# A change to a kernel

A Trainium2 kernel in raw Bass. Each change is traced through the code before it is run; then its result is given, and at the end why.

## The inputs

From the reference program:

~~~python
D_MODEL = 1024
BATCH = 1
SEQ = 1024
DEPTH = 1
GLA_HEADS = 4
GLA_DK = 64
GLA_DV = 128
GLA_QK_WIDTH = GLA_HEADS * GLA_DK
GLA_WIDTH = GLA_HEADS * GLA_DV
GATE_RANK = 16
GATE_NORMALIZER = 16.0
CHUNK = 64
CONV_WIDTH = D_MODEL // 2
CONV_GROUPS = 8
CONV_K = 3
MIX_WIDTH = GLA_WIDTH + CONV_WIDTH
D_FF = int(math.ceil(8 * D_MODEL / 3 / 256) * 256)
NORM_EPS = 1e-6
COL_Q = GLA_QK_WIDTH
COL_K = GLA_QK_WIDTH
COL_V = GLA_WIDTH
COL_G = GLA_WIDTH
COL_A = GATE_RANK
COL_CB = CONV_WIDTH
COL_CC = CONV_WIDTH
COL_CH = CONV_WIDTH
IN_COLS = COL_Q + COL_K + COL_V + COL_G + COL_A + COL_CB + COL_CC + COL_CH
CHUNK_2 = 128
A_WIDTH = D_MODEL
A_GROUPS = 8
A_GROUP_DIM = A_WIDTH // A_GROUPS
N_HEADS = 16
HEAD_DIM = 64
B_WIDTH = N_HEADS * HEAD_DIM
DILATED_PATTERNS = ((128, 1), (512, 4), (2048, 16))
BLOCK = 128
N_BRANCHES = 2
EPS = 1e-6
NEG_INF = -1e30
IN_COLS_2 = 3 * A_WIDTH + 4 * B_WIDTH + N_BRANCHES * D_MODEL
_drawn_inputs = setup_inputs
def setup_inputs(seed=0):
    out = dict(first_inputs(seed))
    for name, value in second_inputs(seed + 1).items():
        if name != "x":
            out[name + "_2"] = value
    return out
def setup_inputs(seed=0):
    import zlib
    import numpy as np
    out = dict(_drawn_inputs(seed))
    spreads = {}
    factors = {'b_gate': 8.0,
     'gla_norm_g': 6.447,
     'norm2_g': 4.673,
     'norm_f_g': 2.711,
     'b_s_2': 8.289,
     'g_v_2': 24.472}
    for name, (base, spread) in spreads.items():
        noise = np.random.default_rng([zlib.crc32(name.encode()), seed]).standard_normal(out[name].shape)
        drawn = base * np.exp(spread * noise) if base else spread * noise
        out[name] = __import__('jax').numpy.asarray(drawn.astype(out[name].dtype))
    for name, factor in factors.items():
        out[name] = (out[name] * factor).astype(out[name].dtype)
    return out
~~~

## The kernel

This version passes the check below. Parts that the changes do not touch are left out, as marked.

~~~python
import concourse.bass as bass
from concourse import mybir
from contextlib import ExitStack
import numpy as np
P = 128
D = 1024
S = 1024
KT = D // P
HALF = 512
EPS = 1e-6
GLA_HEADS, DK, DV, CHUNK, RANK = 4, 64, 128, 64, 16
NCH = S // CHUNK
NBLK = S // P
D_FF = 2816
HEADS, DH = 16, 64
PAIRS = HEADS // 2
U_A = 0
U_Q, U_K, U_V, U_G = 1, 3, 5, 9
U_CONV = 13
U_OUT = 25
FFN = [(33, 8, 49), (57, 8, 73), (81, 6, 93)]
U_AV = 101
U_QKV = 109
U_AU = 133
U_ATT = 141
U_PA, U_PB, U_WO = 173, 181, 189
UNITS = 197
V_G1, V_BG, V_GN, V_CW, V_G2, V_GF, V_H2, V_GV, V_FIN, V_SL = 0, 8, 10, 11, 23, 31, 39, 47, 55, 63
# ... lines 29 to 32 left out
    def plus(self, n):
        return Unit(self.c + n, self.reg, self.a)
# ... lines 35 to 37 left out
    def count(self, n=0):
        return self.c + n if self.reg is None else self.reg * self.a + (self.c + n)
# ... lines 40 to 45 left out
    def count(self, per, k):
        k += per * self.off
        return k if self.reg is None else self.reg * per + k
    def unit(self, m):
        c = U_ATT + 4 * self.off + m
        return Unit(c) if self.reg is None else Unit(c, self.reg, 4)
# ... lines 52 to 68 left out
ACT_STEPS = [
    "O p0 k p1 w p2 p3 e0 p4 e1 a p5 e2 p6 e3 d p7",
    "v0 v1 O e0 w p0 e1 p1 a e2 p2 d e3 p3 q",
# ... lines 72 to 85 stand in the diff
AT_KV = (10, 11)
AT_SCORES = (12, 14, 16, 18)
# ... lines 88 to 93 stand in the diff
    ALU = mybir.AluOpType
    ACT = mybir.ActivationFunctionType
    ctx = ExitStack()
    with ctx:
        at = {}
        top = (nc.sbuf_base + 63) // 64 * 64
        def place(name, cols, dt=f32, offset=None, rows=P):
            nonlocal top
            shape = [rows] + (list(cols) if isinstance(cols, (list, tuple)) else [cols])
            size = 4 * int(np.prod(shape[1:]))
            if offset is None:
                offset, top = top, top + (size + 63) // 64 * 64
            at[name] = offset
            return nc.alloc_sbuf_tensor_at(name, shape, dt, offset=offset)
        XH = place("x_hi", [KT, S], f32r)
        XL = place("x_lo", [KT, S], f32r)
        WR = place("w_raw", [2, KT, P])
        WH = place("w_hi", [2, KT, P], f32r)
        WL = place("w_lo", [2, KT, P], f32r)
        VEC = place("vectors", VECS)
        IDN = place("identity", P)
        ONES = place("ones", P)
        R = place("rstd", S)
        GG = place("gain_product", KT)
        DEC = place("chunk_decay", [2, NCH])
        STAT = place("softmax_stats", [4, 4])
        WGU = place("gate_up_w", 2 * P, rows=RANK)
        XR = place("residual", [KT, S])
        WK = place("work", [20, S])
        wk, xr = at["work"], at["residual"]
        TMP = 16
        MH = place("m_hi", [8, S], f32r, wk)
        ML = place("m_lo", [8, S], f32r, wk + 8 * 4 * S)
        VTOK = place("gla_v_tokens", [NBLK, GLA_HEADS * DV], f32, xr)
        KS = place("gla_k_s", [2, S], f32, xr + 4 * 4096)
        SC = place("gla_scores", [2, NBLK, P], f32, xr + 4 * 4096)
        KTOK = place("gla_k_tokens", [NBLK, GLA_HEADS * DK], f32, xr + 6 * 4096)
        ST = place("gla_states", [2, NCH, DV], f32, wk + U_V * 4096)
        ZE, ZZ, ZB = ([WK[:, c + j] for j in range(2)] for c in (13, 15, 17))
        RESET, GSQ, GT = WK[:, 19], WK[:, 18], WK[:, 19]
        MIXED = [XR[:, 6], XR[:, 7], WK[:, U_V], WK[:, U_V + 1], WK[:, 13], WK[:, 14], WK[:, 15], WK[:, 19]]
        Q2 = place("att_q", S, f32, xr)
        K2 = place("att_k", S, f32, xr + 4096)
        VT = place("att_v", S, f32, xr + 8192)
        QS = place("att_q_split", S, f32r, xr + 12288)
# ... lines 139 to 156 stand in the diff
        PD = psum("dense", [P, 2, S])
        PA = psum("aux", [P, 4, HALF])
# ... lines 159 to 161 left out
        d_ya, d_yb = dram("kept_ya", KT), dram("kept_yb", KT)
        d_ga, d_gb = dram("kept_ga", KT), dram("kept_gb", KT)
        def sem(name):
            return ctx.enter_context(nc.semaphore(name))
        x_in = [sem(f"x_in{k}") for k in range(KT)]
        vec_in, tab_in, gat_in = sem("vec_in"), sem("tab_in"), sem("gat_in")
        consts = sem("consts")
        w_raw = [sem("w_raw0"), sem("w_raw1")]
        w_hi, w_lo, mm_done, evac = sem("w_hi"), sem("w_lo"), sem("mm_done"), sem("evac")
        xh, x_ready = sem("xh"), sem("x_ready")
        sq, acc, ss, rr, rs = sem("sq"), sem("acc"), sem("ss"), sem("rr"), sem("rs")
        xr_scaled = sem("xr_scaled")
        cv, conv_out = sem("dve_step"), sem("conv_out")
        s_t, m_t, mh, m_ready = sem("silu_done"), sem("m_t"), sem("mh"), sem("m_ready")
        z_mm, z_abs, z_add, ga, gd = sem("z_mm"), sem("z_abs"), sem("z_add"), sem("gla_act"), sem("gla_dve")
# ... lines 177 to 179 left out
        g_silu, g_out = sem("g_silu"), sem("g_out")
        av_t, av_g, avn, v_tp, v_tc, mix_mm, mixed = (sem(n) for n in
            ("av_t", "av_g", "avn", "v_tp", "v_tc", "mix_mm", "mixed"))
        w_sel = sem("w_sel")
        sp_x, sp_mx, sp_t = sem("sp_x"), sem("sp_mx"), [sem("sp_t0"), sem("sp_t1")]
        au_g, mx_upd = sem("au_g"), sem("mx_upd")
        q_in, k_in, v_in, mx_in = sem("q_in"), sem("k_in"), sem("v_in"), sem("mx_in")
        q_hi, k_hi, q_lo, k_lo, bias = sem("q_hi"), sem("k_hi"), sem("q_lo"), sem("k_lo"), sem("bias")
        vt_tp, v_hi, v_lo = sem("vt_tp"), sem("v_hi"), sem("v_lo")
        s_ready, ttr, ex, rl, pn = sem("s_ready"), sem("ttr"), sem("ex"), sem("rl"), sem("pn")
        t_ready, ph, pl, pv, o_half, yh = (sem(n) for n in ("t_ready", "ph", "pl", "pv", "o_half", "yh"))
        g_act, ya_up, yb_up = sem("gate_act"), sem("ya_up"), sem("yb_up")
# ... lines 192 to 197 stand in the diff
        def vec(c, n=1):
            return VEC[:, c:c + n]
# ... lines 200 to 206 stand in the diff
            stage(first, 0, head=False)
            stage(first, 1, before=(first, 0))
            with engine.Fori(0, PAIRS - 1) as j:
                now, following = Pair(0, j), Pair(1, j)
                stage(now, 2, before=(now, 1), done=(now, 0))
                stage(now, 3, before=(now, 2), done=(now, 1))
                stage(following, 0, before=(now, 3), done=(now, 2))
                stage(following, 1, before=(following, 0), done=(now, 3))
            stage(final, 2, before=(final, 1), done=(final, 0))
            stage(final, 3, before=(final, 2), done=(final, 1), head=False)
        @block.sync
        def _(sp):
# ... lines 219 to 223 left out
            def loads(c, n):
                if n >= 2:
                    with sp.Fori(0, n // 2) as i:
                        load(Unit(c, i, 2))
                        load(Unit(c + 1, i, 2))
                if n % 2:
                    load(Unit(c + n - 1))
            sp.dma_start(VEC[:], vecs).then_inc(vec_in, 16)
            for k in range(KT):
                sp.dma_start(XR[:, k], xT[k]).then_inc(x_in[k], 16)
                if k < 2:
                    load(Unit(k))
            sp.dma_start(WGU[:], gate_up).then_inc(tab_in, 16)
# ... lines 237 to 259 stand in the diff
                    sp.wait_ge(k_lo, 2 * j + h)
                for t, sm, c in ((Q2, q_in, 0), (K2, k_in, 1)):
                    src = d_qkv[3 * j + c, h * DH:(h + 1) * DH, :]
                    sp.dma_start(t[0:DH], src).then_inc(sm, 16)
                    sp.dma_start(t[DH:P], src).then_inc(sm, 16)
            def load_v(j, first):
                if not first:
                    sp.wait_ge(vt_tp, 2 * j)
                sp.dma_start(VT[:], d_qkv[3 * j + 2]).then_inc(v_in, 16)
# ... lines 269 to 276 stand in the diff
                load(Unit(U_ATT + 2, j, 4))
                load(Unit(U_ATT + 3, j, 4))
# ... lines 279 to 281 left out
                load(Unit(U_ATT + 4, j, 4))
                load(Unit(U_ATT + 5, j, 4))
# ... lines 284 to 289 stand in the diff
                nonlocal n
                if n >= 2:
                    sp.wait_ge(*used[n - 2])
# ... lines 293 to 303 stand in the diff
            for k in range(KT):
                fetch(d_yb[k], m_ready, 22 + k + 1)
# ... lines 306 to 319 left out
        def _(pool):
            def split(u):
                pool.wait_ge(w_hi, u.count(1))
                pool.tensor_tensor(WL[:, u.slot], WR[:, u.slot], WH[:, u.slot].bitcast(f32),
                                   ALU.subtract).then_inc(w_lo, 1)
            def splits(c, n):
                if n >= 2:
                    with pool.Fori(0, n // 2) as i:
                        split(Unit(c, i, 2))
                        split(Unit(c + 1, i, 2))
                if n % 2:
                    split(Unit(c + n - 1))
# ... lines 332 to 349 left out
            splits(U_OUT + 2, U_AV + 4 - U_OUT - 2)
            pool.wait_ge(gat_in, 32)
# ... lines 352 to 358 stand in the diff
                pe.wait_ge(w_hi, u.count(1))
                pe.wait_ge(w_lo, u.count(1))
                if u.c >= 2:
                    pe.wait_ge(evac, u.count(-1))
                for t in range(2):
                    dst = PD[:, u.slot, t * HALF:(t + 1) * HALF]
                    for k in range(nk):
# ... lines 366 to 374 stand in the diff
                            between(t * nk + k)
            def units(c, n, **kw):
                if n >= 2:
                    with pe.Fori(0, n // 2) as i:
                        unit(Unit(c, i, 2), **kw)
                        unit(Unit(c + 1, i, 2), **kw)
                if n % 2:
                    unit(Unit(c + n - 1), **kw)
            def column_sums(count, src, bank=0):
                pe.wait_ge(acc, count)
                for t in range(2):
                    last = pe.matmul(PA[:, bank + t], ONES[:], src[:, t * HALF:(t + 1) * HALF],
                                     start=True, stop=True)
                last.then_inc(ss, 1)
# ... lines 389 to 459 left out
            for u in range(1, U_OUT):
# ... lines 461 to 468 left out
                    norm_sums(AT_NORM.index(u))
                if u in AT_SCORES:
# ... lines 471 to 491 stand in the diff
            units(U_QKV + 2, 4)
            def gating_transposes(g):
                pe.wait_ge(avn, g + 1)
                if g:
                    pe.wait_ge(v_tc, 2 * g)
                for b in range(NBLK):
                    last = pe.transpose(PA[:, b // 4, b % 4 * P:(b % 4 + 1) * P],
# ... lines 499 to 509 stand in the diff
                for b in range(NBLK):
                    last = pe.matmul(PA[:, 2 + b // 4, b % 4 * P:(b % 4 + 1) * P],
# ... lines 512 to 518 stand in the diff
                    pe.wait_ge(v_in, pair.count(16, 16))
                for b in range(4):
                    last = pe.transpose(PA[:, q, b * P:(b + 1) * P],
                                        VT[:, (4 * q + b) * P:(4 * q + b + 1) * P], IDN[:])
                last.then_inc(vt_tp, 1)
# ... lines 524 to 563 left out
            def stage(pair, m, before=None, **have):
                def between(g):
                    for kind, n in steps(PE_STEPS[m % 2][g], before=bool(before), first=m == 0):
# ... lines 567 to 570 left out
                        elif kind == "o":
                            weigh_v(*before, n)
                        else:
# ... lines 574 to 582 stand in the diff
            unit(Unit(U_WO), ready=(x_ready, 40))
            units(U_WO + 1, 7)
            column_sums(SQ_END + 8, WK[:, 0])
        @block.scalar
        def _(act):
            def split(u):
                if u.reg is None and u.c >= UNITS:
                    return
                act.wait_ge(w_raw[u.slot], u.turn(16, 1))
                if u.c >= 2:
                    act.wait_ge(mm_done, u.count(-1))
                act.copy(WH[:, u.slot], WR[:, u.slot]).then_inc(w_hi, 1)
            def splits(c, n):
                if n >= 2:
                    with act.Fori(0, n // 2) as i:
                        split(Unit(c, i, 2))
                        split(Unit(c + 1, i, 2))
                if n % 2:
                    split(Unit(c + n - 1))
# ... lines 602 to 617 left out
            for u in range(1, U_OUT):
# ... lines 619 to 655 left out
                if u in AT_O:
                    h = AT_O.index(u)
                    act.wait_ge(o_mm, h + 1)
                    act.copy(MIXED[h], one(PA[:, 2:4])).then_inc(o_cp, 1)
                    act.wait_ge(o_cp, h + 1)
# ... lines 661 to 685 stand in the diff
                    split(u.plus(2))
                    act.wait_ge(evac, u.count(1))
                    act.activation(WK[:, TMP + 1], WK[:, TMP], ACT.Silu).then_inc(s_t, 1)
                    split(u.plus(3))
                    act.wait_ge(m_t, i + (8 * n + 1))
                    act.copy(MH[:, i], WK[:, TMP + 3]).then_inc(mh, 1)
                if n < 2:
                    splits(down + 2, 8)
                else:
# ... lines 695 to 705 stand in the diff
            for k in range(KT):
                split(Unit(U_AV + k + 2))
                act.wait_ge(evac, U_AV + k + 1)
# ... lines 709 to 713 left out
            def keep(u, t):
                act.wait_ge(evac, u.count(1))
                act.dma_start(d_qkv[u.count(-U_QKV)], WK[:, 12 + t]).then_inc(sp_t[t], 16)
            def keeps(c, n):
                with act.Fori(0, n // 2) as i:
                    for s in range(2):
                        u = Unit(c + s, i, 2)
                        split(u.plus(2))
                        keep(u, s)
# ... lines 723 to 725 left out
            for g in range(KT):
                if g >= 2:
                    act.wait_ge(mix_mm, g - 1)
# ... lines 729 to 735 stand in the diff
                split(u.plus(2))
                act.wait_ge(evac, u.count(1))
# ... lines 738 to 749 stand in the diff
                act.wait_ge(ttr, pair.count(24, steps_before(m) + (b + 1) * (sb + 1)))
# ... lines 751 to 753 left out
            def p_hi(pair, m, k):
                base, sb = steps_before(m), m % 2
                lo = max(0, k - 4 * sb) * P
                bank = k % 2 if sb else 1
                act.wait_ge(t_ready, pair.count(24, base + k + 1))
                if k >= 2:
                    act.wait_ge(pv, pair.count(24, base + k - 1))
                act.copy(PH[:, k % 2, lo:HALF], PA[:, bank, lo:HALF]).then_inc(ph, 1)
            def o_part(pair, m):
                act.wait_ge(pv, pair.count(24, steps_before(m) + 4 + 4 * (m % 2)))
                act.copy(OT[0:DH], PA[DH:P, 3]).then_inc(o_half, 1)
            def gate(pair, m):
# ... lines 766 to 768 left out
                dst = (WK[:, 14], SBG[:], GAB[:, 0], GAB[:, 1])[m]
                act.wait_ge(evac, u.count(1))
                act.activation(dst, WK[:, 12 + u.slot], ACT.Tanh, scale=0.5).then_inc(g_act, 1)
            def store(pair, m):
                if m == 0:
                    act.wait_ge(ya_up, pair.count(1, 1))
                    act.dma_start(d_ya[pair.index()], MXL[:]).then_inc(sp_ya, 16)
                elif m >= 2:
                    act.wait_ge(g_act, pair.count(4, m + 1))
                    act.dma_start((d_ga, d_gb)[m - 2][pair.index()], GAB[:, m - 2]).then_inc(sp_t[m - 2], 16)
            def store_y(pair):
# ... lines 780 to 785 stand in the diff
                    elif kind == "p":
                        p_hi(*before, n)
# ... lines 788 to 801 left out
                    elif kind == "v" and m == 1:
                        if n == 0 and done:
                            act.wait_ge(pv, pair.count(24, 0))
# ... lines 805 to 829 stand in the diff
                if k == 0:
# ... lines 831 to 837 stand in the diff
                act.wait_ge(m1, k + 1)
                hi_part(k, XR[:, k], 0.5)
# ... lines 840 to 848 left out
        def _(dve):
            def lo_part(k, src, n, scale=None, H=XH, L=XL, made=xh, ready=x_ready):
                dve.wait_ge(made, n)
                if scale is None:
                    dve.tensor_tensor(L[:, k], src, H[:, k].bitcast(f32), ALU.subtract).then_inc(ready, 1)
                else:
                    dve.scalar_tensor_tensor(L[:, k], src, scale, H[:, k].bitcast(f32),
                                             ALU.mult, ALU.subtract).then_inc(ready, 1)
# ... lines 857 to 876 left out
            def scaled(u, dst):
                dve.wait_ge(mm_done, u.count(1))
                return dve.tensor_tensor(dst, PD[:, u.slot], R[:], ALU.mult).then_inc(evac, 1)
# ... lines 880 to 948 left out
            for u in range(U_OUT):
# ... lines 950 to 968 left out
                else:
                    O = MIXED[4 + c]
# ... lines 971 to 979 left out
                if u in AT_SCORES:
# ... lines 981 to 999 stand in the diff
                    scaled(u, WK[:, TMP])
                    scaled(u.plus(1), WK[:, TMP + 2])
                    dve.wait_ge(evac, u.count(2))
                    dve.wait_ge(s_t, i + (8 * n + 1))
                    dve.tensor_tensor(WK[:, TMP + 3], WK[:, TMP + 1], WK[:, TMP + 2], ALU.mult).then_inc(m_t, 1)
                    dve.wait_ge(mh, i + (8 * n + 1))
                    dve.tensor_tensor(ML[:, i], WK[:, TMP + 3], MH[:, i].bitcast(f32), ALU.subtract
                                      ).then_inc(m_ready, 1)
# ... lines 1008 to 1013 stand in the diff
                            dst = WK[:, TMP + 2 + t]
                            if k == 0:
                                dve.tensor_copy(dst, WK[:, TMP + t]).then_inc(acc, 1)
# ... lines 1017 to 1026 stand in the diff
            dve.wait_ge(rr, 3)
            chain(dve.scalar_tensor_tensor(V_, one(PA[:, 2:4]), 1.0 / D, U_, ALU.mult, ALU.mult))
            chain(dve.tensor_scalar(V_, V_, EPS, None, ALU.add))
            chain(dve.reciprocal(V_, V_))
            dve.tensor_tensor(V_, V_, U_, ALU.mult).then_inc(rr, 1)
# ... lines 1032 to 1039 left out
            def keep(u, first=False):
                if not first:
                    dve.wait_ge(sp_t[u.slot ^ 1], (u.plus(-U_QKV)).turn(16, 0))
                scaled(u, WK[:, 12 + (u.slot ^ 1)])
# ... lines 1044 to 1050 left out
            dve.wait_ge(rs, 5)
            for g in range(KT):
# ... lines 1053 to 1075 stand in the diff
            def head_q(pair, h):
                dve.wait_ge(q_hi, pair.count(2, h + 1))
                dve.scalar_tensor_tensor(QS[DH:P], Q2[DH:P], DH ** -0.5, QS[DH:P].bitcast(f32),
                                         ALU.mult, ALU.subtract).then_inc(q_lo, 1)
# ... lines 1080 to 1085 stand in the diff
                b, c = i - 4 * sb, c0 // HALF
                bank = 0 if sb and n % 2 else 2
# ... lines 1088 to 1107 left out
            def p_lo(pair, m, k):
                base, sb = steps_before(m), m % 2
                lo = max(0, k - 4 * sb) * P
                bank = k % 2 if sb else 1
                dve.wait_ge(ph, pair.count(24, base + k + 1))
                dve.tensor_tensor(PL[:, k % 2, lo:HALF], PA[:, bank, lo:HALF],
                                  PH[:, k % 2, lo:HALF].bitcast(f32), ALU.subtract).then_inc(pl, 1)
            def o_out(pair, m):
                h, sb = m // 2, m % 2
                dve.wait_ge(o_half, pair.count(4, m + 1))
                if m == 0:
# ... lines 1119 to 1140 stand in the diff
                    elif kind == "n":
                        normed(pair, m, n)
                    elif kind == "l":
# ... lines 1144 to 1152 stand in the diff
                        head_q(*after(pair, m))
                    elif kind == "k":
                        head_k(pair, m // 2)
                    elif kind == "z":
                        u = before[0].unit(before[1])
                        if before[1] >= 2:
                            dve.wait_ge(g_act, before[0].count(4, before[1] - 1))
# ... lines 1160 to 1162 left out
                    elif kind == "v" and m == 1:
                        dve.wait_ge(v_hi, pair.count(2, n + 1))
                        blk = VHL[:, :, 4 * n:4 * n + 4].rearrange("p h b d -> p b h d")
# ... lines 1166 to 1192 stand in the diff
                dve.scalar_tensor_tensor(XR[:, k], src, 1.0, PD[:, u.slot], ALU.add, ALU.mult
                                         ).then_inc(evac, 1)
            for k in range(KT):
                u = Unit(U_PB + k)
                src = loaded(LD_GB + k)
                dve.wait_ge(mm_done, u.c + 1)
# ... lines 1199 to 1252 left out
    count = sum(((d % r == 0) & (d <= w)).astype(np.float64) for w, r in ((128, 1), (512, 4), (2048, 16)))
    count = count * (d >= 0)
    logm = np.where(count > 0, np.log(np.maximum(count, 1)), -1e30).astype(np.float32)
    dist = np.where(count > 0, d, 0).astype(np.float32)
# ... lines 1257 to 1270 left out
~~~

## The check

Each version is built for the chip and then run in the instruction-level simulator with its race detector on. The run must end, and the outputs must be finite and agree with the reference within bounds. A version can fail by a data race, a semaphore race, a deadlock, NaN or inf, wrong values, a read of memory that it has not written, or a refusal by the build. The simulator fills memory that was never written with NaN and refuses most reads of bytes that still belong to an earlier tile.

## Change 1, to the kernel above

~~~diff
--- before.py
+++ after.py
@@ -72,14 +72,15 @@
 ]
 DVE_STEPS = [
     "O l0 k l1 z l2 r0 l3 r1 n0 l4 r2 n1 l5 r3 n2 l6 m n3 l7",
-    "v0 r0 v1 O r1 r2 z n0 l0 y r3 r4 n1 l1 r5 m r6 r7 n2 l2 b n3 l3 q",
+    "v0 r0 v1 O r1 r2 z n0 l0 r3 r4 n1 l1 r5 m r6 r7 n2 l2 b n3 l3 q",
 ]
-PE_REST = "t0 t1 o0 t2 o1 t3 o2 t4 o3 t5 o4 t6 o5 t7 o6 o7"
+PE_REST = "t0 t1/o0 t2/o1 t3/o2 t4/o3 t5/o4 t6/o5 t7/o6/o7///////".split("/")
+REST = "O X0 p0 p1 X1 X2 p2 X3 p3 X4 p4 X5 p5 X6 p6 X7 p7"
 def steps(text, before=True, done=True, head=True, first=True):
     for x in text.split():
         kind, n = x[0], int(x[1:] or 0)
-        if not ((kind in "topwlzamd" and not before) or (kind in "Oy" and not done)
-                or (kind in "bqk" and not head) or (kind in "vy" and not first)):
+        if not ((kind in "topwlzamd" and not before) or (kind == "O" and not done)
+                or (kind in "bqk" and not head) or (kind == "v" and not first)):
             yield kind, n
 AT_Z = 2
 AT_TURN = {5: (0, 1), 6: (2, 3, 4, 5), 7: (6, 7), 8: (8, 9), 9: (10, 11)}
@@ -88,6 +89,7 @@
 AT_O = (13, 15, 17, 19)
 AT_NORM = (14, 16, 18, 20)
 AT_SILU = 12
+AT_SPLIT = {21: (0, 1, 2), 22: (3, 4), 23: (5, 6), 24: (7,)}
 GD_ALL = 14
 def two_blocks(nc, xT, weights, vecs, gate_up, mix_w, mix_b, dist, logm, ident, out):
     f32, f32r = mybir.dt.float32, mybir.dt.float32r
@@ -139,18 +141,21 @@
         KH = place("att_k_hi", S, f32r, xr + 16384)
         KL = place("att_k_lo", S, f32r, xr + 20480)
         VHL = place("att_v_split", [2, NBLK, P], f32r, xr + 24576)
-        DIST = place("distances", S, f32, wk)
-        LOGM = place("log_counts", S, f32, wk + 4096)
-        BH = place("att_bias", S, f32, wk + 8192)
-        PH = place("att_p_hi", [2, HALF], f32r, wk + 12288)
-        PL = place("att_p_lo", [2, HALF], f32r, wk + 16384)
-        Y = place("att_y", S, f32, wk + 20480)
-        MXL = place("att_mixed", S, f32, wk + 24576)
-        SBG = place("att_b_gate", S, f32, wk + 28672)
-        GAB = place("att_gates", [2, S], f32, wk + 32768)
+        PB1 = place("att_p_late", [4, S], f32, wk)
+        PB0 = place("att_p_early", [4, HALF], f32, wk + 10 * 4096)
+        PH = place("att_p_hi", [2, HALF], f32r, wk + 4 * 4096)
+        PL = place("att_p_lo", [2, HALF], f32r, wk + 5 * 4096)
+        Y = place("att_y", S, f32, wk + 6 * 4096)
+        MXL = place("att_mixed", S, f32, wk + 7 * 4096)
+        DIST = place("distances", S, f32, wk + 8 * 4096)
+        LOGM = place("log_counts", S, f32, wk + 9 * 4096)
         OT = place("att_o_half", HALF, f32, wk + 15 * 4096)
-        PB1 = place("att_p_late", [4, S], f32, wk + TMP * 4096)
-        PB0 = place("att_p_early", [4, HALF], f32, wk + 40960)
+        BH = place("att_bias", S, f32, wk + TMP * 4096)
+        SBG = place("att_b_gate", S, f32, wk + 17 * 4096)
+        GAB = place("att_gates", [2, S], f32, wk + 18 * 4096)
+        WKR = place("work_split", [20, S], f32r, wk)
+        MIX_H = [WKR[:, t] for t in (9, 10, 11, 12, 2, 3, 4, 7)]
+        MIX_L = [WKR[:, t] for t in (0, 1, U_V, U_V + 1, 13, 14, 15, 19)]
         PBS = [PB0, PB1]
         def psum(name, shape):
             return ctx.enter_context(nc.psum_tensor(name, shape, f32))
@@ -192,6 +197,7 @@
         gated = sem("gated")
         sp_ya = sem("sp_ya")
         ld = [sem("ld0"), sem("ld1")]
+        a_in = [sem(f"y_a_in{t}") for t in range(3)]
         m1 = sem("merged")
         fin, outs = sem("fin"), sem("outs")
         turns = sem("turns")
@@ -200,7 +206,7 @@
         def one(t):
             return t.rearrange("p a n -> p (a n)")
         SQ_NORM2, SQ_F, SQ_V, SQ_END = 8, 16, 32, 40
-        LD_YA, LD_YB, LD_GB, LD_X = 0, 8, 24, 32
+        LD_YB, LD_GB, LD_X = 0, 16, 24
         block = ctx.enter_context(nc.Block())
         def all_stages(engine, stage):
             first, final = Pair(0), Pair(PAIRS - 1)
@@ -237,23 +243,14 @@
             sp.dma_start(IDN[:], ident).then_inc(tab_in, 16)
             loads(2, 22)
             sp.wait_ge(o_mm, GLA_HEADS)
-            for k in range(6):
+            for k in range(KT):
+                if k >= 6:
+                    sp.wait_ge(x_ready, 8 + k - 6 + 1)
                 sp.dma_start(XR[:, k], xT[k]).then_inc(x_in[k], 16)
-            loads(24, 4)
-            for k in (6, 7):
-                sp.wait_ge(x_ready, 8 + k - 6 + 1)
-                sp.dma_start(XR[:, k], xT[k]).then_inc(x_in[k], 16)
-            loads(28, U_AV + 4 - 28)
+            loads(24, U_AV + 4 - 24)
             sp.dma_start(WK[:, 10], mix_w).then_inc(gat_in, 16)
             sp.dma_start(WK[:, 11], mix_b).then_inc(gat_in, 16)
-            loads(U_AV + 4, U_ATT + 2 - U_AV - 4)
-            sp.wait_ge(sp_x, 16 * KT)
-            sp.wait_ge(sp_mx, 16 * KT)
-            for t in range(2):
-                sp.wait_ge(sp_t[t], 16 * 12)
-            sp.wait_ge(mm_done, U_ATT)
-            sp.dma_start(DIST[:], dist).then_inc(tab_in, 16)
-            sp.dma_start(LOGM[:], logm).then_inc(tab_in, 16)
+            loads(U_AV + 4, U_AU + 2 - U_AV - 4)
             def load_qk(j, h, first):
                 if not first:
                     sp.wait_ge(q_lo, 2 * j + h)
@@ -269,8 +266,16 @@
             def load_mixed(j):
                 sp.wait_ge(sp_ya, 16 * j + 16)
                 sp.dma_start(MXL[:], d_mix[j + 1]).then_inc(mx_in, 16)
+            sp.wait_ge(mix_mm, KT)
+            sp.dma_start(DIST[:], dist).then_inc(tab_in, 16)
+            sp.dma_start(LOGM[:], logm).then_inc(tab_in, 16)
+            sp.wait_ge(sp_x, 16 * KT)
+            for t in range(2):
+                sp.wait_ge(sp_t[t], 16 * 12)
             load_qk(0, 0, True)
             load_v(0, True)
+            loads(U_AU + 2, 8)
+            sp.wait_ge(sp_mx, 16 * KT)
             sp.dma_start(MXL[:], d_mix[0]).then_inc(mx_in, 16)
             with sp.Fori(0, PAIRS - 1) as j:
                 load_qk(j, 1, False)
@@ -284,6 +289,14 @@
             load_qk(PAIRS - 1, 1, False)
             for m in range(4):
                 load(Unit(U_ATT + 4 * (PAIRS - 1) + 2 + m))
+            sp.wait_ge(sp_ya, 16 * KT)
+            sp.wait_ge(q_lo, HEADS)
+            sp.wait_ge(k_lo, HEADS)
+            sp.wait_ge(vt_tp, 2 * PAIRS)
+            for k in range(KT):
+                if k >= 3:
+                    sp.wait_ge(x_ready, 32 + k - 3 + 1)
+                sp.dma_start(XR[:, k % 3], d_ya[k]).then_inc(a_in[k % 3], 16)
             n = 0
             used = []
             def fetch(src, by, count):
@@ -293,11 +306,6 @@
                 used.append((by, count))
                 sp.dma_start(WK[:, TMP + n % 2], src).then_inc(ld[n % 2], 16)
                 n += 1
-            sp.wait_ge(sp_ya, 16 * KT)
-            sp.wait_ge(mm_done, U_PA)
-            sp.wait_ge(yh, 4 * PAIRS)
-            for k in range(KT):
-                fetch(d_ya[k], x_ready, 32 + k + 1)
             sp.wait_ge(sp_x, 16 * 2 * KT)
             for t in range(2):
                 sp.wait_ge(sp_t[t], 16 * (12 + KT))
@@ -352,7 +360,24 @@
             w3 = WK[:, 10].rearrange("p (g t) -> p g t", t=P)
             pool.affine_select(out=w3, in_=w3, compare_op=ALU.is_ge, fill=0.0, base=0,
                                pattern=[[0, KT], [1, P]], channel_multiplier=-1).then_inc(w_sel, 1)
-            splits(U_AV + 4, UNITS - U_AV - 4)
+            splits(U_AV + 4, U_ATT + 2 - U_AV - 4)
+            def stage(pair, m, before=None, done=None, head=True):
+                if m == 1 and done:
+                    gate_y(done[0])
+                if before:
+                    split(pair.unit(m).plus(1))
+                if m == 1:
+                    pool.wait_ge(gated, pair.count(2, 1))
+                    pool.wait_ge(mx_in, pair.count(16, 16))
+                    pool.tensor_tensor(MXL[:], MXL[:], WK[:, 14], ALU.mult).then_inc(ya_up, 1)
+            def gate_y(pair):
+                pool.wait_ge(yh, pair.count(4, 4))
+                pool.wait_ge(gated, pair.count(2, 2))
+                pool.tensor_tensor(Y[:], Y[:], SBG[:], ALU.mult).then_inc(yb_up, 1)
+            all_stages(pool, stage)
+            split(Unit(U_PA + 1))
+            gate_y(Pair(PAIRS - 1))
+            splits(U_PA + 2, UNITS - U_PA - 2)
         @block.tensor
         def _(pe):
             def unit(u, H=XH, L=XL, nk=KT, ready=None, between=None):
@@ -366,9 +391,10 @@
                         if ready and t == 0:
                             pe.wait_ge(ready[0], ready[1] + k + 1)
                         tok = slice(t * HALF, (t + 1) * HALF)
-                        pe.matmul(dst, WH[:, u.slot, k], H[:, k, tok], start=(k == 0), stop=False)
-                        pe.matmul(dst, WH[:, u.slot, k], L[:, k, tok], start=False, stop=False)
-                        last = pe.matmul(dst, WL[:, u.slot, k], H[:, k, tok], start=False, stop=(k == nk - 1))
+                        hi, lo = (H[k][:, tok], L[k][:, tok]) if isinstance(H, list) else (H[:, k, tok], L[:, k, tok])
+                        pe.matmul(dst, WH[:, u.slot, k], hi, start=(k == 0), stop=False)
+                        pe.matmul(dst, WH[:, u.slot, k], lo, start=False, stop=False)
+                        last = pe.matmul(dst, WL[:, u.slot, k], hi, start=False, stop=(k == nk - 1))
                         if t == 1 and k == nk - 1:
                             last.then_inc(mm_done, 1)
                         if between:
@@ -471,21 +497,23 @@
                     scores(AT_SCORES.index(u))
                 if u in AT_O:
                     outputs(AT_O.index(u))
-            unit(Unit(U_OUT), ready=(x_ready, 8))
-            units(U_OUT + 1, 7)
+            unit(Unit(U_OUT), H=MIX_H, L=MIX_L, ready=(x_ready, 8))
+            units(U_OUT + 1, 7, H=MIX_H, L=MIX_L)
             for n, (first, tiles, down) in enumerate(FFN):
                 if n == 0:
-                    unit(Unit(first), ready=(x_ready, 16))
-                    column_sums(16, WK[:, TMP + 2])
+                    unit(Unit(first), ready=(x_ready, 16),
+                         between=lambda g: column_sums(16, WK[:, TMP + 2]) if g == 8 else None)
                     unit(Unit(first + 1))
                     units(first + 2, 2 * tiles - 2)
                 else:
                     units(first, 2 * tiles)
                 unit(Unit(down), H=MH, L=ML, nk=tiles, ready=(m_ready, 8 * n))
                 units(down + 1, 7, H=MH, L=ML, nk=tiles)
-            unit(Unit(U_AV), ready=(x_ready, 24))
-            column_sums(31, WK[:, TMP + 2])
-            column_sums(32, WK[:, TMP + 3], 2)
+            def both_sums(g):
+                if g == 8:
+                    column_sums(31, WK[:, TMP + 2])
+                    column_sums(32, WK[:, TMP + 3], 2)
+            unit(Unit(U_AV), ready=(x_ready, 24), between=both_sums)
             units(U_AV + 1, 7)
             units(U_QKV, 2)
             column_sums(SQ_V + 8, WK[:, TMP + 2])
@@ -499,11 +527,7 @@
                                         WK[:, g, b * P:(b + 1) * P], IDN[:])
                     if b % 4 == 3:
                         last.then_inc(v_tp, 1)
-            pe.wait_ge(w_sel, 1)
-            gating_transposes(0)
-            for g in range(KT):
-                if g + 1 < KT:
-                    gating_transposes(g + 1)
+            def mixing(g):
                 pe.wait_ge(v_tc, 2 * g + 2)
                 if g:
                     pe.wait_ge(mixed, g)
@@ -512,7 +536,12 @@
                                      WK[:, 8 + g % 2, b * P:(b + 1) * P], WK[:, 10, g * P:(g + 1) * P],
                                      start=True, stop=True)
                 last.then_inc(mix_mm, 1)
-            units(U_QKV + 6, 18)
+            pe.wait_ge(w_sel, 1)
+            for g in range(KT):
+                gating_transposes(g)
+                unit(Unit(U_QKV + 6 + g))
+                mixing(g)
+            units(U_QKV + 6 + KT, 18 - KT)
             units(U_AU, 8)
             def v_transposes(pair, q):
                 if q == 0:
@@ -574,9 +603,10 @@
                             v_transposes(pair, n)
                 unit(pair.unit(m), between=between)
             all_stages(pe, stage)
-            for kind, k in steps(PE_REST):
-                (turn_p if kind == "t" else weigh_v)(Pair(PAIRS - 1), 3, k)
-            unit(Unit(U_PA), ready=(x_ready, 32))
+            def rest(g):
+                for kind, k in steps(PE_REST[g]):
+                    (turn_p if kind == "t" else weigh_v)(Pair(PAIRS - 1), 3, k)
+            unit(Unit(U_PA), ready=(x_ready, 32), between=rest)
             units(U_PA + 1, 7)
             unit(Unit(U_PB), H=MH, L=ML, ready=(m_ready, 22))
             units(U_PB + 1, 7, H=MH, L=ML)
@@ -661,25 +691,25 @@
                     if h:
                         act.wait_ge(o_ss, h)
                     act.activation(GSQ, MIXED[h], ACT.Square).then_inc(o_sq, 1)
+                for k in AT_SPLIT.get(u, ()):
+                    if k < 4:
+                        act.wait_ge(g_out, k + 1)
+                    else:
+                        act.wait_ge(conv_out, k - 3)
+                    act.copy(MIX_H[k], MIXED[k]).then_inc(xh, 1)
             def hi_part(k, src, scale=None):
                 if scale is None:
                     act.copy(XH[:, k], src).then_inc(xh, 1)
                 else:
                     act.activation(XH[:, k], src, ACT.Copy, scale=scale).then_inc(xh, 1)
             for k in range(KT):
-                if k < 4:
-                    act.wait_ge(g_out, k + 1)
-                else:
-                    act.wait_ge(conv_out, k - 3)
-                hi_part(k, MIXED[k])
-            for k in range(KT):
                 split(Unit(U_OUT + k + 2))
                 act.wait_ge(evac, U_OUT + k + 1)
+                hi_part(k, XR[:, k], vec(V_G2 + k))
                 square(XR[:, k], SQ_NORM2 + k)
-            for k in range(KT):
-                hi_part(k, XR[:, k], vec(V_G2 + k))
             root(2, WK[:, TMP + 3])
             act.preload_act_table(ACT.Silu)
+            act.wait_ge(gd, GD_ALL + 1)
             for n, (first, tiles, down) in enumerate(FFN):
                 with act.Fori(0, tiles) as i:
                     u = Unit(first, i, 2)
@@ -695,11 +725,9 @@
                     for k in range(8):
                         split(Unit(down + 2 + k))
                         act.wait_ge(evac, down + k + 1)
+                        hi_part(k, XR[:, k], GG[:, k:k + 1])
                         square(XR[:, k], SQ_F + 2 * k)
                         square(XR[:, k], SQ_F + 2 * k + 1, vec(V_GF + k))
-            act.wait_ge(gd, GD_ALL + 1)
-            for k in range(KT):
-                hi_part(k, XR[:, k], GG[:, k:k + 1])
             act.wait_ge(rr, 4)
             act.activation(R[:], WK[:, 8], ACT.Sqrt).then_inc(rs, 1)
             act.activation(WK[:, 9], WK[:, TMP + 3], ACT.Sqrt).then_inc(rs, 1)
@@ -729,7 +757,16 @@
                 for q in range(2):
                     act.wait_ge(v_tp, 2 * g + q + 1)
                     act.copy(WK[:, 8 + g % 2, q * HALF:(q + 1) * HALF], PA[:, q]).then_inc(v_tc, 1)
-            keeps(U_QKV + 6, 18)
+                u = Unit(U_QKV + 6 + g)
+                split(u.plus(2))
+                keep(u, g % 2)
+            keeps(U_QKV + 6 + KT, 18 - KT)
+            def head_q(pair, h):
+                act.wait_ge(q_in, pair.count(64, 32 * h + 32))
+                act.activation(QS[:], Q2[:], ACT.Copy, scale=DH ** -0.5).then_inc(q_hi, 1)
+            def head_k(pair, h):
+                act.wait_ge(k_in, pair.count(64, 32 * h + 32))
+                act.copy(KH[:], K2[:]).then_inc(k_hi, 1)
             act.preload_act_table(ACT.Gelu_apprx_tanh)
             for k in range(KT):
                 u = Unit(U_AU + k)
@@ -738,12 +775,9 @@
                 act.activation(WK[:, 14 + k % 2], WK[:, 12 + k % 2], ACT.Gelu_apprx_tanh).then_inc(au_g, 1)
                 act.wait_ge(mx_upd, k + 1)
                 act.dma_start(d_mix[k], WK[:, k]).then_inc(sp_mx, 16)
-            def head_q(pair, h):
-                act.wait_ge(q_in, pair.count(64, 32 * h + 32))
-                act.activation(QS[:], Q2[:], ACT.Copy, scale=DH ** -0.5).then_inc(q_hi, 1)
-            def head_k(pair, h):
-                act.wait_ge(k_in, pair.count(64, 32 * h + 32))
-                act.copy(KH[:], K2[:]).then_inc(k_hi, 1)
+                if k == 4:
+                    head_q(Pair(0), 0)
+                    head_k(Pair(0), 0)
             def exp_block(pair, m, b):
                 sb = m % 2
                 w = (4 * sb + b + 1) * P
@@ -780,6 +814,8 @@
                 act.wait_ge(yb_up, pair.count(1, 1))
                 act.dma_start(d_yb[pair.index()], Y[:]).then_inc(sp_x, 16)
             def stage(pair, m, before=None, done=None, head=True):
+                if m == 1 and not done:
+                    act.wait_ge(sp_mx, 16 * KT)
                 for kind, n in steps(ACT_STEPS[m % 2], bool(before), bool(done), head, m < 2):
                     if kind == "e":
                         exp_block(pair, m, n)
@@ -805,25 +841,25 @@
                         act.wait_ge(vt_tp, pair.count(2, n + 1))
                         act.copy(VHL[:, :, 4 * n:4 * n + 4, 0:DH].rearrange("p h b d -> p b h d"),
                                  PA[:, n].rearrange("p (b h d) -> p b h d", h=2, d=DH)).then_inc(v_hi, 1)
-            head_q(Pair(0), 0)
-            head_k(Pair(0), 0)
             act.preload_act_table(ACT.Exp)
             all_stages(act, stage)
             final = Pair(PAIRS - 1)
-            o_part(final, 2)
-            for k in range(8):
-                p_hi(final, 3, k)
+            act.wait_ge(mm_done, U_PA)
+            for kind, k in steps(REST):
+                if kind == "O":
+                    o_part(final, 2)
+                elif kind == "p":
+                    p_hi(final, 3, k)
+                else:
+                    act.wait_ge(a_in[k % 3], 16 * (k // 3 + 1))
+                    hi_part(k, XR[:, k % 3], 0.5)
+            split(Unit(U_PA + 1))
             o_part(final, 3)
-            split(Unit(U_PA + 1))
             gate(final, 3)
             store(final, 3)
             store_y(final)
             def loaded(n):
                 act.wait_ge(ld[n % 2], 16 * (n // 2 + 1))
-            act.wait_ge(mm_done, U_PA)
-            for k in range(KT):
-                loaded(LD_YA + k)
-                hi_part(k, WK[:, TMP + k % 2])
             for k in range(KT):
                 n = LD_YB + 2 * k
                 loaded(n)
@@ -831,7 +867,7 @@
                     for t in range(2):
                         act.wait_ge(sp_t[t], 16 * (12 + KT))
                     act.wait_ge(sp_x, 16 * 2 * KT)
-                act.copy(MH[:, k], WK[:, TMP + n % 2]).then_inc(mh, 1)
+                act.activation(MH[:, k], WK[:, TMP + n % 2], ACT.Copy, scale=0.5).then_inc(mh, 1)
                 split(Unit(U_PA + k + 2))
             for k in range(KT):
                 split(Unit(U_PB + k + 2))
@@ -981,19 +1017,22 @@
                     gla_scores(AT_SCORES.index(u))
                 if u in AT_NORM:
                     gla_norm(AT_NORM.index(u))
-            for k in range(KT):
-                lo_part(k, MIXED[k], 8 + k + 1)
+                for k in AT_SPLIT.get(u, ()):
+                    dve.wait_ge(xh, 8 + k + 1)
+                    dve.tensor_tensor(MIX_L[k], MIXED[k], MIX_H[k].bitcast(f32), ALU.subtract
+                                      ).then_inc(x_ready, 1)
             def add_to_residual(u, k):
                 dve.wait_ge(mm_done, u.count(1))
                 dve.tensor_tensor(XR[:, k], PD[:, u.slot], XR[:, k], ALU.add).then_inc(evac, 1)
             for k in range(KT):
                 dve.wait_ge(x_in[k], 32)
                 add_to_residual(Unit(U_OUT + k), k)
+                lo_part(k, XR[:, k], 16 + k + 1, vec(V_G2 + k))
                 add_square(SQ_NORM2 + k, k == 0, WK[:, TMP + 2])
-            for k in range(KT):
-                lo_part(k, XR[:, k], 16 + k + 1, vec(V_G2 + k))
             mean_recip(2, 2, WK[:, TMP + 3], D)
             dve.wait_ge(rs, 2)
+            dve.tensor_tensor(GG[:], vec(V_GF, KT), vec(V_H2, KT), ALU.mult).then_inc(gd, 1)
+            dve.wait_ge(gd, GD_ALL + 1)
             for n, (first, tiles, down) in enumerate(FFN):
                 with dve.Fori(0, tiles) as i:
                     u = Unit(first, i, 2)
@@ -1008,6 +1047,7 @@
                 for k in range(KT):
                     add_to_residual(Unit(down + k), k)
                     if n == 2:
+                        lo_part(k, XR[:, k], 24 + k + 1, GG[:, k:k + 1])
                         for t in range(2):
                             m = SQ_F + 2 * k + t
                             dve.wait_ge(sq, m + 1)
@@ -1017,10 +1057,6 @@
                             else:
                                 dve.wait_ge(acc, m - 1)
                                 dve.tensor_tensor(dst, dst, WK[:, TMP + t], ALU.add).then_inc(acc, 1)
-            dve.tensor_tensor(GG[:], vec(V_GF, KT), vec(V_H2, KT), ALU.mult).then_inc(gd, 1)
-            dve.wait_ge(gd, GD_ALL + 1)
-            for k in range(KT):
-                lo_part(k, XR[:, k], 24 + k + 1, GG[:, k:k + 1])
             U_, V_ = WK[:, TMP + 3], WK[:, 8]
             dve.wait_ge(ss, 4)
             mean_recip(3, 3, U_, D)
@@ -1053,23 +1089,15 @@
                 dve.scalar_tensor_tensor(WK[:, g], WK[:, g], vec(V_GV + g), RV, ALU.mult, ALU.mult
                                          ).then_inc(avn, 1)
             for g in range(KT):
+                keep(Unit(U_QKV + 6 + g))
                 dve.wait_ge(mix_mm, g + 1)
                 dve.tensor_tensor(WK[:, g].rearrange("p (b t) -> p b t", t=P),
                                   PA[:, 2:4].rearrange("p a (b t) -> p (a b) t", t=P),
                                   WK[:, 11, g * P:(g + 1) * P].unsqueeze(1).to_broadcast([P, NBLK, P]),
                                   ALU.add).then_inc(mixed, 1)
-            with dve.Fori(0, 9) as i:
+            with dve.Fori(0, (18 - KT) // 2) as i:
                 for s in range(2):
-                    keep(Unit(U_QKV + 6 + s, i, 2))
-            for s in range(2):
-                dve.wait_ge(sp_t[s], 16 * 12)
-            for k in range(KT):
-                if k >= 2:
-                    dve.wait_ge(au_g, k - 1)
-                scaled(Unit(U_AU + k), WK[:, 12 + k % 2])
-                dve.wait_ge(au_g, k + 1)
-                dve.wait_ge(mixed, KT)
-                dve.tensor_tensor(WK[:, k], WK[:, k], WK[:, 14 + k % 2], ALU.mult).then_inc(mx_upd, 1)
+                    keep(Unit(U_QKV + 6 + KT + s, i, 2))
             def head_bias(pair, h):
                 dve.scalar_tensor_tensor(BH[:], DIST[:], VEC[:, bass.ds(pair.index(2, V_SL + h), 1)],
                                          LOGM[:], ALU.mult, ALU.add).then_inc(bias, 1)
@@ -1080,6 +1108,20 @@
             def head_k(pair, h):
                 dve.wait_ge(k_hi, pair.count(2, h + 1))
                 dve.tensor_tensor(KL[:], K2[:], KH[:].bitcast(f32), ALU.subtract).then_inc(k_lo, 1)
+            for s in range(2):
+                dve.wait_ge(sp_t[s], 16 * 12)
+            for k in range(KT):
+                if k >= 2:
+                    dve.wait_ge(au_g, k - 1)
+                scaled(Unit(U_AU + k), WK[:, 12 + k % 2])
+                dve.wait_ge(au_g, k + 1)
+                dve.wait_ge(mixed, KT)
+                dve.tensor_tensor(WK[:, k], WK[:, k], WK[:, 14 + k % 2], ALU.mult).then_inc(mx_upd, 1)
+                if k == 4:
+                    dve.wait_ge(tab_in, 64)
+                    head_bias(Pair(0), 0)
+                    head_q(Pair(0), 0)
+                    head_k(Pair(0), 0)
             def biased(pair, m, n):
                 i, c0, w = chunks_of(m)[n]
                 base, sb = steps_before(m), m % 2
@@ -1119,22 +1161,15 @@
                     dve.wait_ge(sp_x, pair.count(16, 16 * KT))
                 dve.tensor_tensor(Y[h * DH:(h + 1) * DH, sb * HALF:(sb + 1) * HALF], PA[0:DH, 3],
                                   OT[0:DH], ALU.add).then_inc(yh, 1)
-            def gate_y(pair):
-                dve.wait_ge(yh, pair.count(4, 4))
-                dve.wait_ge(gated, pair.count(2, 2))
-                dve.scalar_tensor_tensor(Y[:], Y[:], 0.5, SBG[:], ALU.mult, ALU.mult).then_inc(yb_up, 1)
             def gate(pair, m):
                 if m < 2:
                     T = (WK[:, 14], SBG[:])[m]
                     dve.wait_ge(g_act, pair.count(4, m + 1))
                     dve.scalar_tensor_tensor(T, T, 1.0, WK[:, 12 + pair.unit(m).slot], ALU.add, ALU.mult
                                              ).then_inc(gated, 1)
-                if m == 0:
-                    dve.wait_ge(gated, pair.count(2, 1))
-                    dve.wait_ge(mx_in, pair.count(16, 16))
-                    dve.scalar_tensor_tensor(MXL[:], MXL[:], 0.5, WK[:, 14], ALU.mult, ALU.mult
-                                             ).then_inc(ya_up, 1)
             def stage(pair, m, before=None, done=None, head=True):
+                if m == 1 and not done:
+                    dve.wait_ge(sp_mx, 16 * KT)
                 for kind, n in steps(DVE_STEPS[m % 2], bool(before), bool(done), head, m < 2):
                     if kind == "r":
                         biased(pair, m, n)
@@ -1144,9 +1179,6 @@
                         p_lo(*before, n)
                     elif kind == "O":
                         o_out(*done)
-                    elif kind == "y":
-                        if m == 1:
-                            gate_y(done[0])
                     elif kind == "b":
                         head_bias(*after(pair, m))
                     elif kind == "q":
@@ -1166,27 +1198,24 @@
                         dve.tensor_tensor(blk[:, :, :, DH:P],
                                           PA[:, n].rearrange("p (b h d) -> p b h d", h=2, d=DH),
                                           blk[:, :, :, 0:DH].bitcast(f32), ALU.subtract).then_inc(v_lo, 1)
-            dve.wait_ge(tab_in, 64)
-            head_bias(Pair(0), 0)
-            head_q(Pair(0), 0)
-            head_k(Pair(0), 0)
             all_stages(dve, stage)
             final = Pair(PAIRS - 1)
-            o_out(final, 2)
-            for k in range(8):
-                p_lo(final, 3, k)
-            o_out(final, 3)
-            gate_y(final)
+            for kind, k in steps(REST):
+                if kind == "O":
+                    o_out(final, 2)
+                elif kind == "p":
+                    p_lo(final, 3, k)
+                else:
+                    lo_part(k, XR[:, k % 3], 32 + k + 1, 0.5)
             dve.wait_ge(g_act, final.count(4, 2))
             scaled(final.unit(3), WK[:, 12 + final.unit(3).slot])
-            for k in range(KT):
-                lo_part(k, WK[:, TMP + k % 2], 32 + k + 1)
+            o_out(final, 3)
             def loaded(n):
                 dve.wait_ge(ld[n % 2], 16 * (n // 2 + 1))
                 return WK[:, TMP + n % 2]
             for k in range(KT):
                 n = LD_YB + 2 * k
-                lo_part(k, WK[:, TMP + n % 2], 22 + k + 1, H=MH, L=ML, made=mh, ready=m_ready)
+                lo_part(k, WK[:, TMP + n % 2], 22 + k + 1, 0.5, H=MH, L=ML, made=mh, ready=m_ready)
                 u = Unit(U_PA + k)
                 dve.wait_ge(mm_done, u.c + 1)
                 src = loaded(n + 1)
~~~

### Trace

1. The hunks in order.
   - DVE steps lose `y`. PE_REST becomes a per-group list. REST is new.
   - AT_SPLIT is new.
   - The work area is laid out again: PB1 in tiles 0-3, PH 4, PL 5, Y 6, MXL 7, DIST 8, LOGM 9, PB0 10-11, OT 15, BH 16, SBG 17, GAB 18-19. WKR aliases all twenty tiles; MIX_H and MIX_L are lists of its tiles.
   - `a_in` semaphores are new, and LD indices drop by 8.
   - SP: XR reload, table loads and first q/k/v loads move; `d_ya` goes through XR 0-2.
   - Pool takes both multiplications into Y and MXL, and splits by stage.
   - PE: list operands, sums inside units, mixing interleaved with units, `rest` inside U_PA.
   - ACT and DVE: early splits, GG earlier, head work at `k == 4`, the factor 0.5 moved.

2. PE_REST: nine texts, "t0 t1" to "o7", then seven empties, make 16 entries. `between(t * nk + k)` gives 0 to 15. The index fits.

3. Can U_PA deadlock with REST?
   - PE group 0 waits x_ready 33, which X0 gives, then issues t0 and t1. ACT's p0 and p1 need just those, so X1 and X2 follow.
   - Group 1 takes X1 and issues o0 and t2; p2 needs t_ready 3 and pv base+1, both given there. X3 comes after p2, and PE waits for it only in group 3.
   - Group 6 waits for X6, which stands after p5; t5 and o3 are in group 4. p7 needs t7 and o5, both in group 6; X7 stands before p7 and after p6, whose t6 and o4 are in group 5.
   - No cycle closes in the printed waits.

4. Are XR 0-2 free for `d_ya`? They held Q2, K2 and VT. SP waits `q_lo` and `k_lo` 16, each behind ACT's hi read, and `vt_tp` 16. For k=3 the wait is x_ready 33, the last reader of slot 0. ACT waits a_in[0] at 16, 32 and 48 for k=0, 3, 6; one load per slot is in flight. DVE reads after xh 33 and up. XH is overwritten only after `act.wait_ge(mm_done, U_PA)`, so the last attention unit has read it.

5. MIX tiles. MIX_H 0-3 lie on WK 9-12, written after g_out k+1. MIX_H 4-7 lie on WK 2, 3, 4, 7. ST covers WK 5-8, whose last reader is the output of head 3 at unit 19, before unit 22. MIX_L 2-7 are written in place over MIXED, elementwise at the same addresses, after ACT's read (`dve.wait_ge(xh, 8 + k + 1)`). The temporaries of the convolution (lines 950-979) are left out, so nothing is claimed of them. AT_SPLIT asks for conv_out 1 at unit 22, 3 at unit 23, 4 at unit 24; the producing lines are not shown.

6. Does the XR reload starve the weights? SP has loaded units 2..23, then waits x_ready 9 and 10 before unit 24. Those come at unit 21, and PE and DVE need only units up to 21 for that. If ACT's split runs two ahead, it wants 23, which is loaded. loads(24, 81) covers 24..104, and the next call starts at 105 = U_AV+4. XR6 is reread only by MIXED[0], finished by x_ready 9; XR7 by 10.

7. U_OUT. XH is rewritten in this loop while PE reads MIX tiles, not XH. Squares go to WK 16-17, the sum to 18. MIX_L[7] is WK 19; `mean_recip(2, 2, WK[:, TMP + 3], D)` writes it only after column sums that PE issues inside the first FFN unit, after all U_OUT units. MH/ML writes also follow an FFN evac. Both f32r operands are written through f32r views.

8. FFN end. hi_part at down unit k follows evac down+k+1; the down units read MH and ML, so XH is free. GG is written before the FFN, and both engines wait gd GD_ALL+1. The x_ready and xh runs stay 16..24, 24..32.

9. Mixing, g=0: transposes need avn 1. ACT copies after v_tp 1 and 2, then split(117) waits mm_done 116, which PE gives by running unit 115 before mixing(0). DVE keeps unit 115 (slot 1, so WK 12) and ACT stores with t=0: same tile; the wait is 16*3, matching three earlier stores. At g=2 ACT waits mix_mm 1 before reusing WK 8. At g=7 mixing waits mixed 7. The ten remaining units start at 123, tile 12 again.

10. New homes against old users. DIST and LOGM enter WK 8-9 after `sp.wait_ge(mix_mm, KT)`, the last read of the token tiles. tab_in 64 is four DMAs, waited in full. PB0 is written in stage 0 by DVE, which has already waited mix_mm 8 and, for its own reads of WK 11, `dve.wait_ge(mixed, KT)`. PB1, PH, PL, Y lie on WK 0-6, still being sent to d_mix; is a write possible earlier? PB1 and PH/PL start in stage 1, and ACT and DVE there begin with `wait_ge(sp_mx, 16 * KT)`. MXL is loaded by SP after the same wait. QS and KH at k == 4 follow q_in and k_in, behind sp_x 128.

11. AU loop, k == 4: SP issues the q/k loads after sp_t 192 each, which needs units to U_AU-1 only; weights reach U_AU+1 by then. ACT gives q_hi after mx_upd 5; DVE increments mx_upd 5 before waiting q_hi. SP then loads U_AU+2..U_ATT+1 before sp_mx. ACT at k=5 splits U_AU+7, in that range. No cycle.

12. Pool stages. Splits: up to U_ATT+1 first, then unit(m)+1 for each stage with `before`: U_ATT+2 .. U_PA, then U_PA+1, then U_PA+2 to 196. Every unit once, in order. In stage 1 of pair j+1, gate_y waits yh 4j+4, which DVE's `O` gives from o_half and pv, needing no new split. Then ya_up waits gated 2j+1 and mx_in; ACT's `w` precedes `d`, so w_hi is present.

13. Overwrites around Pool. WK 14 is rewritten by ACT's next gate after `act.wait_ge(ya_up, ...)`. Y is rewritten after the sp_x wait, behind yb_up. SBG is rewritten in stage 2; store_y waits yb_up, though its call line in the stage is left out. The operands of Pool's two multiplications are all fp32 in SBUF, legal, and core k's partitions are fed through semaphores.

14. Factor 0.5: dropped from both products, restored in `hi_part(k, XR[:, k % 3], 0.5)`, the lo_part with 0.5, and both MH and ML forms. Each side is halved once.

15. Tail. ld counts restart at LD_YB = 0, sixteen for YB and GA, then 16 and 24; each `loaded(n)` matches fetch n. WK 16-17 held BH and SBG. The first fetch follows sp_x 256, which follows store_y, yb_up, yh 32 and so DVE's last read of BH. MH[0] on PB1 is behind the same chain, since yh needs the last pv. ACT's o_part(final, 3) waits pv; DVE scales unit 172 before it and does not depend on it; Pool's gate_y follows. Unit 174 needs evac 173, given by that scaled call.

16. Weighing: no printed line leaves an access unordered, a count off or a cycle. The riskiest new access is PB1/PH/PL over the mixed tiles still in DMA, closed by `wait_ge(sp_mx, 16 * KT)` at stage 1. What remains is the unseen convolution temporaries under MIX_H and MIX_L. The forecast is a pass.

Verdict before the run: it passes the check (chance of passing: 80 in 100).

### Result

The version passed the check.

## Why change 1 passed

A near version deadlocked:

~~~text
DeadlockException: Deadlock detected!
simulate(): machine quiescent with 6 timeline(s) still parked — deadlock:
  Core 0: SP waits for ACT, ACT waits for SP.
  The program has branches, so an instruction said to be still to come may never run.
  Core 0: SP is stuck at I-208 (EventSemaphore, just before kernel.py:260): sp_t0 (Sem163) is 176 and must be >= 192. ACT I-7338 (DMACopy, kernel.py:744) adds 16 on each pass of its loop, and ACT is stuck in that loop at I-9652; 2 more instructions would add to it.
[cut]
~~~

From that version to this one:

~~~diff
--- before.py
+++ after.py
@@ -251,5 +251,5 @@
             sp.dma_start(WK[:, 10], mix_w).then_inc(gat_in, 16)
             sp.dma_start(WK[:, 11], mix_b).then_inc(gat_in, 16)
-            loads(U_AV + 4, U_AU - U_AV - 4)
+            loads(U_AV + 4, U_AU + 2 - U_AV - 4)
             def load_qk(j, h, first):
                 if not first:
@@ -275,5 +275,5 @@
             load_qk(0, 0, True)
             load_v(0, True)
-            loads(U_AU, 10)
+            loads(U_AU + 2, 8)
             sp.wait_ge(sp_mx, 16 * KT)
             sp.dma_start(MXL[:], d_mix[0]).then_inc(mx_in, 16)
~~~

The easiest place to break was SP's new order. It now waits `sp.wait_ge(sp_t[t], 16 * 12)` before it sends the later weights. On ACT, `split(u.plus(2))` stands before `keep(u, s)`, so the twelfth store on sp_t0, of unit 131, comes after the split of unit 133 = U_AU; the twelfth on sp_t1, of unit 132, comes after that of 134. `loads(U_AV + 4, U_AU + 2 - U_AV - 4)` sends 30 units, 105 to 134, before the wait, and so keeps it right.

The near version's `loads(U_AV + 4, U_AU - U_AV - 4)` sends 28 units, 105 to 132; `loads(U_AU, 10)` stands behind the wait. The message has sp_t0 at 176, which is 11 stores of 16, with 192 required, and ACT stuck in the loop that should add the rest. I-9652 is likely the `w_raw` wait in the split of unit 133; the message does not name its semaphore. The cycle is SP waiting for a store and ACT waiting for a weight load behind SP's wait. The rule comes from the code and the message: SP issues in program order, so a load behind a wait cannot feed the work that the wait needs.

On a chip. No chip run of this version is shown, and a pass in the simulator leaves that open.

The trace in hindsight. The forecast was right. Step 11 came nearest to the deciding place, but gave a false need: "which needs units to U_AU-1 only". The twelfth stores come after `split(u.plus(2))` for units 133 and 134, so weights to U_AU+1 are needed. Its next words, "weights reach U_AU+1 by then", are true and close the risk, but were treated as slack. By its stated need the near version, which loads to 132, would also have been safe.

Step 5 left the convolution temporaries open on left-out lines; the pass settles that doubt for the simulator only. Step 13 rested on an unseen `store_y` call. The counts in steps 2, 3, 6, 9 and 15 recount correctly, and so do the split ranges in step 12. Step 12 has one wrong count: in stage 1 of pair j+1, `pool.wait_ge(gated, pair.count(2, 1))` waits for 2j+3, not 2j+1, which is the count for pair j; the order it describes is not changed by this.

To carry over. When a wait is moved ahead of weight loads on the issuing queue, find the last increment it needs and list everything its engine does before it, prefetch splits two units ahead included. The loads before the wait must cover all of those units.
